# A change to a kernel

A Trainium2 kernel in Tile. Each change is traced through the code before it is run; then its result is given, and at the end why.

## The inputs

From the reference program:

~~~python
D_MODEL = 1024
BATCH = 1
SEQ = 256
DEPTH = 2
N_MIXERS = 2
POOL_WINDOWS = (2, 4, 8, 16)
POOL_GROUPS = len(POOL_WINDOWS)
POOL_GROUP_DIM = D_MODEL // POOL_GROUPS
N_HEADS = 16
N_KV_GROUPS = 4
HEADS_PER_GROUP = N_HEADS // N_KV_GROUPS
HEAD_DIM = D_MODEL // N_HEADS
Q_DIM = N_HEADS * HEAD_DIM
KV_DIM = N_KV_GROUPS * HEAD_DIM
N_BRANCHES = 3
IN_PROJ_DIM = Q_DIM + 2 * N_BRANCHES * KV_DIM + N_BRANCHES * N_HEADS
CMP_STRIDE = 16
CMP_BLOCK = 2 * CMP_STRIDE
CMP_HIDDEN = 2 * HEAD_DIM
SEL_BLOCK = 64
SEL_TOP_N = 16
WINDOW = 512
Q_BLOCK = 64
FORCE_BONUS = 1.0e3
NEG_INF = -1.0e30
ROPE_THETA = 10000.0
ATTN_SCALE = HEAD_DIM ** -0.5
D_FF = 2816
N_EXPERTS = 8
TOP_K = 2
D_FF_EXPERT = 3584
LN_EPS = 1e-5
ALPHA = (2 * DEPTH) ** 0.25
BETA = (8 * DEPTH) ** -0.25
kernel_name = "hybrid_pool_nsa_moe_deepnorm"
_drawn_inputs = setup_inputs
def setup_inputs(seed: int = 0) -> dict:
    key = jax.random.key(seed)
    keys = iter(jax.random.split(key, 32))
    nrm = lambda shape, s: jax.random.normal(next(keys), shape, jnp.float32) * s
    na = (DEPTH + 1) // 2
    nb = DEPTH // 2
    return {
        "x": nrm((BATCH, SEQ, D_MODEL), 1.0),
        "ln_g": 1.0 + nrm((DEPTH, 2, D_MODEL), 0.05),
        "ln_b": nrm((DEPTH, 2, D_MODEL), 0.02),
        "pool_w": nrm((na, POOL_GROUPS, POOL_GROUP_DIM, POOL_GROUP_DIM), BETA * POOL_GROUP_DIM ** -0.5),
        "pool_scale": 1.0 + nrm((na, D_MODEL), 0.1),
        "nsa_w_in": nrm((nb, D_MODEL, IN_PROJ_DIM), D_MODEL ** -0.5),
        "nsa_pe_k": nrm((nb, CMP_BLOCK, HEAD_DIM), 0.1),
        "nsa_w1_k": nrm((nb, CMP_BLOCK * HEAD_DIM, CMP_HIDDEN), (CMP_BLOCK * HEAD_DIM) ** -0.5),
        "nsa_w2_k": nrm((nb, CMP_HIDDEN, HEAD_DIM), CMP_HIDDEN ** -0.5),
        "nsa_pe_v": nrm((nb, CMP_BLOCK, HEAD_DIM), 0.1),
        "nsa_w1_v": nrm((nb, CMP_BLOCK * HEAD_DIM, CMP_HIDDEN), (CMP_BLOCK * HEAD_DIM) ** -0.5),
        "nsa_w2_v": nrm((nb, CMP_HIDDEN, HEAD_DIM), CMP_HIDDEN ** -0.5),
        "nsa_w_out": nrm((nb, Q_DIM, D_MODEL), BETA * Q_DIM ** -0.5),
        "ffn_w_gu": nrm((na, D_MODEL, 2 * D_FF), D_MODEL ** -0.5),
        "ffn_w_down": nrm((na, D_FF, D_MODEL), BETA * D_FF ** -0.5),
        "moe_router": nrm((nb, D_MODEL, N_EXPERTS), D_MODEL ** -0.5),
        "moe_w_gu": nrm((nb, N_EXPERTS, D_MODEL, 2 * D_FF_EXPERT), D_MODEL ** -0.5),
        "moe_w_down": nrm((nb, N_EXPERTS, D_FF_EXPERT, D_MODEL), BETA * D_FF_EXPERT ** -0.5),
    }
def setup_inputs(seed=0):
    import zlib
    import numpy as np
    out = dict(_drawn_inputs(seed))
    spreads = {}
    factors = {'nsa_pe_k': 23.788, 'nsa_pe_v': 4.115}
    for name, (base, spread) in spreads.items():
        noise = np.random.default_rng([zlib.crc32(name.encode()), seed]).standard_normal(out[name].shape)
        drawn = base * np.exp(spread * noise) if base else spread * noise
        out[name] = __import__('jax').numpy.asarray(drawn.astype(out[name].dtype))
    for name, factor in factors.items():
        out[name] = (out[name] * factor).astype(out[name].dtype)
    return out
~~~

## The kernel

This version passes the check below. Parts that the changes do not touch are left out, as marked.

~~~python
import math
from contextlib import ExitStack
import numpy as np
import concourse.bass as bass
import concourse.tile as tile
from concourse import mybir
from concourse._compat import with_exitstack
F32 = mybir.dt.float32
F32R = mybir.dt.float32r
BF16 = mybir.dt.bfloat16
I32 = mybir.dt.int32
U32 = mybir.dt.uint32
# ... lines 13 to 15 left out
P = 128
T = 256
D = 1024
KC = 8
# ... lines 20 to 25 left out
HD = 64
NE = 8
FE = 3584
SMALL = 64
# ... lines 30 to 32 left out
ALPHA = 4.0 ** 0.25
# ... lines 34 to 37 left out
_COLS = {}
def _layout():
    at = 0
# ... lines 41 to 48 left out
def constants():
    c = np.zeros((P, _NCOL), np.float32)
    def put(name, a):
        at, n = _COLS[name]
# ... lines 53 to 79 left out
    for G in range(2):
# ... lines 81 to 89 left out
    A = np.zeros((P, 4, T), np.float32)
# ... lines 91 to 102 left out
class Units:
    def __init__(self, nc, hl):
        self.nc, self.hl = nc, hl
        self.specs, self.high, self.ready, self.kept, self.at = [], [], [], {}, 0
        self.once, self.raw, self.base = [], [], 0
    def add(self, src, n=2048, own=None, name=None, whole=False):
        self.specs.append((src, n, own, name, whole))
    def fetch(self, k=1):
        for _ in range(k):
# ... lines 112 to 133 left out
    def low(self, k=1, pool=False):
        for _ in range(k):
            if not self.high:
                return
            H, L, raw, n, name = self.high.pop(0)
            if L is not None:
                eng = self.nc.gpsimd if pool else self.nc.vector
                eng.tensor_sub(L[:, :n], raw[:, :n], H[:, :n].bitcast(F32))
            if name is None:
                self.ready.append((H, L))
            else:
                self.kept[name] = (H, L)
    def ahead(self, k=1, pool=False):
        for _ in range(k):
# ... lines 148 to 152 left out
    def take(self, name=None):
        return self.ready.pop(0) if name is None else self.kept.pop(name)
@with_exitstack
def hybrid_trunk(ctx: ExitStack, tc: tile.TileContext, a, out):
# ... lines 157 to 159 left out
    cp = ctx.enter_context(tc.tile_pool(name="cp", bufs=1))
    actp = ctx.enter_context(tc.tile_pool(name="actp", bufs=1))
    lnp = ctx.enter_context(tc.tile_pool(name="lnp", bufs=1))
    small = ctx.enter_context(tc.tile_pool(name="small", bufs=2))
    rp = ctx.enter_context(tc.tile_pool(name="rp", bufs=1))
# ... lines 165 to 167 left out
    W = Units(nc, front.enter_context(tc.tile_pool(name="hlp", bufs=3)))
    W.raw = [(rawp, "raw")]
    nkeep = _COLS["upper"][0]
    keep = cp.tile([P, nkeep], F32, name="keep")
    ncst = _COLS["pool0"][0] - nkeep
    cst = front.enter_context(tc.tile_pool(name="cstp", bufs=1)).tile([P, ncst], F32, name="cst")
    def C(name, rows=P):
        at, n = _COLS[name]
        return keep[:rows, at:at + n] if at < nkeep else cst[:rows, at - nkeep:at - nkeep + n]
    ident = C("ident")
    TS = [slice(t * P, (t + 1) * P) for t in range(2)]
    NS = [slice(n * 512, (n + 1) * 512) for n in range(2)]
# ... lines 180 to 233 left out
    def layer_norm(r, x, fs, gb, dst, i, after=None):
# ... lines 235 to 242 left out
    def transposed(src, t, q, H, L, bank, later=False):
# ... lines 244 to 249 left out
        def low():
            nc.vector.tensor_sub(L[:, 4 * q:4 * q + 4, TS[t]], v, hd.bitcast(F32))
# ... lines 252 to 254 left out
    ND = NFC // 2
    LAST = 4
# ... lines 257 to 291 left out
        for G in range(4):
# ... lines 293 to 303 left out
    with tc.tile_pool(name="psf", bufs=2, space=PSUM) as psf:
# ... lines 305 to 310 left out
        with tc.tile_pool(name="poolp", bufs=1) as pp:
            at = _COLS["pool0"][0]
# ... lines 313 to 368 left out
        with tc.tile_pool(name="ffnp", bufs=2) as fp:
# ... lines 370 to 411 left out
            ws = {i: W.take("dn" if i == ND - LAST else None) for i in range(ND - LAST, ND)}
# ... lines 413 to 454 left out
        npool = nsa.enter_context(tc.tile_pool(name="nsap", bufs=1))
        wp = nsa.enter_context(tc.tile_pool(name="nsaw", bufs=4, reuse_waits="tile"))
# ... lines 457 to 466 left out
        def rope(pu):
# ... lines 468 to 470 left out
            nc.vector.tensor_mul(t1.rearrange("p (t h d) -> p t h d", t=2, d=32),
                                 pu.rearrange("p (t h d) -> p t h d", t=2, d=32),
                                 cos[:, :, None, :].to_broadcast([P, 2, 8, 32]))
            sb = sin[:, :, None, :].to_broadcast([P, 2, 4, 32])
# ... lines 475 to 480 left out
        def keys_high(b, q3):
            tag = "p1" if b else "hl"
            kH = wp.tile([P, 8, 2, HD], F32R, tag=tag, name=f"kH{b}", bufs=2)
            nc.scalar.activation(kH, q3[:, :, None, :].to_broadcast([P, 8, 2, HD]), AF.Copy)
            return kH
        def keys_low(b, q3, kH):
            tag = "p1" if b else "hl"
            kL = wp.tile([P, 8, 2, HD], F32R, tag=tag, name=f"kL{b}", bufs=2)
            nc.vector.tensor_sub(kL, q3[:, :, None, :].to_broadcast([P, 8, 2, HD]), kH.bitcast(F32))
# ... lines 490 to 501 left out
        def queries_split(u, q3):
            hl = wp.tile([P, 8, 2, HD], F32R, tag="hl", name=f"hlq{u}", bufs=2)
            nc.scalar.activation(hl[:, :, 0, :], q3, AF.Copy)
            nc.vector.tensor_sub(hl[:, :, 1, :], q3, hl[:, :, 0, :].bitcast(F32))
            return hl
        def queries_flip(u, hl, tr):
            for t in range(2):
                pt = tr(f"qt{u}{t}")
                for i in range(4):
                    nc.tensor.transpose(pt[:, i * P:(i + 1) * P].bitcast(F32R),
                                        hl[:, 4 * t + i].rearrange("p s d -> p (s d)"), identR)
                dst = qT[u // 2][:, 4 * (u % 2):4 * (u % 2) + 4, TS[t]]
                nc.scalar.activation(dst, pt.rearrange("p (h n) -> p h n", h=4), AF.Copy)
        vv = npool.tile([P, 2, 2, NG, HD], F32, name="vv")
        def values_in(b, pu):
            nc.scalar.activation(vv[:, b].rearrange("p t g d -> p (t g d)"), pu, AF.Copy)
        def compress_in(s, pu):
            kd = wp.tile([P, 2, 4, 2, HD], F32, tag="hl", name=f"kd{s}", bufs=2)
            nc.scalar.activation(kd.rearrange("p t g s d -> p (t g) s d"),
                                 pu.rearrange("p (a d) -> p a d", d=HD)[:, :, None, :].to_broadcast([P, 8, 2, HD]),
# ... lines 522 to 531 left out
        gates = npool.tile([P, 2, NH, 3], F32, name="gates")
        WH, WL = (w[:, :384].rearrange("p (c n) -> p c n", c=KC) for w in W.take())
        pg = fbank("acc", "pgate")
        for c in range(KC):
            mm3(pg[:48, :T], WH[:, c, :], WL[:, c, :], xH[:, c, :], xL[:, c, :], c == 0, c == KC - 1)
# ... lines 537 to 542 left out
        hl = queries_split(0, q3)
        kL1 = keys_low(1, q3b, kH1)
        W.fetch(1)
        nc.scalar.activation(gT, pg[:48, :T], AF.Tanh, scale=0.5)
        w = W.take()
# ... lines 548 to 551 left out
        W.low(1)
        values_in(1, pu)
        queries_flip(0, hl, tr)
        W.fetch(1)
        w = W.take()
# ... lines 557 to 560 left out
        for t in range(2):
            nc.tensor.transpose(pg2[:, t * 48:(t + 1) * 48], gT[:, TS[t]], ident[:48, :48])
        keys_flip(1, 1, kL1, kTL, tr)
        nc.vector.tensor_scalar(gates.rearrange("p t h b -> p (t h b)"), pg2[:, :96], 0.5, 0.5,
                                op0=ALU.mult, op1=ALU.add)
        W.fetch(1)
        project(w, pu, 1)
        kd = {0: compress_in(0, pu)}
        W.low(1)
    psn = nsa.enter_context(tc.tile_pool(name="psn", bufs=1, space=PSUM, reuse_waits="tile"))
    def bank(tag, name):
        return psn.tile([P, 512], F32, tag=tag, name=name, bufs={"S": 3, "T": 2, "O": 2, "A": 1}[tag])
    def tr(name):
        return bank("T", name)
    def unit(name, tag="A"):
        w = W.take()
        pu = bank(tag, name)
# ... lines 578 to 581 left out
    kcX = npool.tile([P, NG, 2, 16], F32R, name="kcX")
    vbd = npool.tile([P, 2, 4, P], F32, name="vbd")
    pcT = npool.tile([P, 2, T], F32, name="pcT")
    for s in range(2):
        nc.gpsimd.memset(kcT[s][:, 512:], 0.0)
    def compress_flip(s):
        for t in range(2):
            pt = bank("T", f"kct{s}{t}")
            for g in range(4):
                nc.tensor.transpose(pt[:, g * P:(g + 1) * P], kd[s][:, t, g].rearrange("p s d -> p (s d)"), ident)
            src = pt.rearrange("p (g n s) -> p g n s", g=4, s=2)
            dst = kcT[s][:, :512].rearrange("p (g n) -> p g n", g=4)[:, :, t * 64:(t + 1) * 64]
            nc.scalar.copy(dst[0:64], src[0:64, :, :, 0])
            nc.vector.tensor_copy(dst[64:128], src[64:128, :, :, 1])
    h1 = {}
    stack = npool.tile([P, 64], F32, name="stack")
    even = npool.tile([P, 64], F32, name="even")
    nc.gpsimd.tensor_add(stack, ident[:, :64], ident[:, 64:])
# ... lines 600 to 606 stand in the diff
            r = slice(j % 2 * 64, j % 2 * 64 + 64)
            nc.tensor.matmul(ph[r, :P], win, w1[s][:, j, :], start=j < 2, stop=j > 13)
        for j in range(16):
            r = slice(j % 4 * 32, j % 4 * 32 + 32)
            nc.tensor.matmul(ph[r, P:2 * P], cw[:, s, j:j + 1].to_broadcast([P, 32]), w1[s][:, j, :],
                             start=j < 4, stop=j > 11)
        hs = wp.tile([P, 2 * P], F32, tag="e1", name=f"hs{s}")
        nc.scalar.copy(hs, ph[:, :2 * P])
        return ph, hs
    def silu_part(s, h):
        ph, hs = h
        nc.tensor.matmul(ph[:, 256:320], hs[:, :P], stack, start=True, stop=False)
        nc.tensor.matmul(ph[:, 256:320], hs[:, P:], even, start=False, stop=True)
        th = wp.tile([P, 64], F32, tag="e1", name=f"th{s}")
        nc.scalar.activation(th, ph[:, 256:320], AF.Tanh)
        return th
    def silu_rest(s, h, th):
        h1[s] = wp.tile([P, 64], F32, tag="e1", name=f"h1{s}")
        nc.vector.scalar_tensor_tensor(h1[s], th, 1.0, h[0][:, 256:320], op0=ALU.add, op1=ALU.mult)
    def silu(s, h):
        silu_rest(s, h, silu_part(s, h))
    def second(s):
        pk = bank("T" if s else "S", f"pkc{s}")
# ... lines 630 to 633 left out
    def ckeys(kc):
# ... lines 635 to 637 left out
        nc.vector.tensor_mul(t1, pv, C("ccos", 64)[:, None, :].to_broadcast([64, 2, 32]))
        for z in range(2):
            nc.vector.tensor_mul(t2[:, z, :], pv[:, 1 - z, :], C("csin", 64))
# ... lines 641 to 643 left out
        t1b = t1.rearrange("p s d -> p (s d)")[:, None, :].to_broadcast([64, 2, HD])
# ... lines 645 to 647 left out
    def ckeys_flip(kh):
        pt = bank("T", "pkcT")
# ... lines 650 to 653 left out
    def cvalues_spread(vc):
        rep = C("rep", 64).rearrange("p (G r) -> p G r", G=2)
        pr = bank("T", "prep")
        for G in range(2):
            nc.tensor.matmul(pr[:, G * 64:(G + 1) * 64], rep[:, G, :], vc, start=True, stop=True)
        for G in range(2):
            nc.vector.tensor_mul(vbd[:, G].rearrange("p c (s d) -> p (c s) d", s=2),
                                 pr[:, None, G * 64:(G + 1) * 64].to_broadcast([P, 8, HD]),
                                 C("bd")[:, :, None].to_broadcast([P, 8, HD]))
    def cscores(G):
        pc = bank("T", f"pc{G}")
# ... lines 665 to 669 left out
    def cmasked(G, pc):
        sc = wp.tile([P, 2, 8, 16], F32, tag="e1", name=f"sc{G}")
        s3 = sc.rearrange("p t h n -> p (t h) n")
        mk = C("maskc").rearrange("p (t n) -> p t n", t=2)[:, :, None, :].to_broadcast([P, 2, 8, 16])
        p4 = pc.rearrange("p (t h z n) -> p t h z n", t=2, z=2, n=16)
        nc.vector.tensor_add(sc, p4[:, :, :, 0, :], mk)
        nc.vector.tensor_add(sc, p4[:, :, :, 1, :], sc)
        return sc
    def cweights(G, sc):
        s3 = sc.rearrange("p t h n -> p (t h) n")
        mx = wp.tile([P, 16], F32, tag="e0", name=f"cmx{G}", bufs=12)
        nc.vector.reduce_max(mx, s3, axis=AX.X)
        nc.vector.tensor_sub(s3, s3, mx[:, :, None].to_broadcast([P, 16, 16]))
        nc.scalar.activation(sc, sc, AF.Exp, scale=SCALE)
    def cnormal(G, sc):
        s3 = sc.rearrange("p t h n -> p (t h) n")
# ... lines 686 to 689 left out
        nc.vector.tensor_mul(sm, sm, C("anyc")[:, :, None].to_broadcast([P, 2, 8]))
        nc.vector.tensor_mul(s3, s3, sm.rearrange("p t h -> p (t h)")[:, :, None].to_broadcast([P, 16, 16]))
    def cflip(G, sc):
        pt = bank("T", f"pct{G}")
        for t in range(2):
            nc.tensor.transpose(pt[:, TS[t]], sc[:, t].rearrange("p h n -> p (h n)"), ident)
        nc.vector.tensor_copy(pcT[:, G, :], pt[:, :T])
    st = {}
    def scores(k):
# ... lines 699 to 702 left out
        causal = causB[:, None, :].to_broadcast([P, 2, P])
        for part in range(3):
            s = z["s", part] = bank("S", f"s{k}{part}")
            K, q = (T, TS[1]) if part else (P, TS[0])
            for n, i in enumerate((j, j + 2) if part == 0 else (j + 2 * (part - 1),)):
# ... lines 708 to 712 left out
    def maxima(k, part):
        z = st[k]
        K = T if part else P
        at = slice(2 + 2 * part, 4 + 2 * part) if part else slice(0, 4)
        nc.vector.reduce_max(z["mx"][:, at], z["s", part].rearrange("p (h k) -> p h k", k=K), axis=AX.X)
        nc.vector.tensor_scalar(z["nm"][:, at], z["mx"][:, at], -SCALE, None, op0=ALU.mult)
# ... lines 719 to 726 left out
    def weigh(k):
# ... lines 728 to 734 left out
        for b in range(2):
            for n, p in ((0, "p0"), (4, "p1")):
                for i in range(2):
                    c = 2 * i + b
                    if b:
                        nc.scalar.mul(z[p][:, c, :], z[p][:, c, :], f[:, n + c:n + c + 1])
                    else:
                        nc.vector.tensor_scalar(z[p][:, c, :], z[p][:, c, :], f[:, n + c:n + c + 1], None, op0=ALU.mult)
    wx = actp.tile([P, 4, 512], F32, tag="x1", name="wx")
    wx2 = npool.tile([P, 2, 512], F32, name="wx2")
    nw = []
    def flip(k, part, eng):
        z = st[k]
        pt = bank("T", f"pt{k}{part}")
        if part < 2:
            for i in range(2):
                nc.tensor.transpose(pt[:, i * T:i * T + P], z["p0"][:, 2 * i + part, :], ident)
                nc.tensor.transpose(pt[:, i * T + P:(i + 1) * T], z["p1"][:, 2 * i + part, 0:P], ident)
        else:
            for b in range(2):
                for i in range(2):
                    nc.tensor.transpose(pt[:, (2 * b + i) * P:(2 * b + i + 1) * P], z["p1"][:, 2 * i + b, P:], ident)
# ... lines 757 to 764 left out
    def apply(g):
        po[g] = bank("O", f"po{g}")
# ... lines 767 to 776 left out
    def finish(g):
        if g == 0:
            for z in range(2):
                oo[z] = kp.tile([P, KC, T], F32R, tag=f"o{z}", name=f"o{'HL'[z]}")
        for ch in range(2):
            c = 2 * g + ch
            nc.tensor.matmul(po[g][:, ch * T:(ch + 1) * T], vbd[:, c // 4, c % 4, :], pcT[:, c // 4, :],
                             start=False, stop=ch == 1)
        ov = po[g].rearrange("p (c q) -> p c q", c=2)
        s = slice(2 * g, 2 * g + 2)
        nc.scalar.activation(oo[0][:, s, :], ov, AF.Copy)
        nc.vector.tensor_sub(oo[1][:, s, :], ov, oo[0][:, s, :].bitcast(F32))
    wt = []
    def wout(u, t, n):
        WH, WL = (z.rearrange("p (k n) -> p k n", k=2) for z in wt[u])
        for k in range(2):
# ... lines 793 to 799 stand in the diff
        weigh(k)
        if first is not None:
# ... lines 802 to 807 stand in the diff
            maxima(k + 1, 0)
        flip(k, 2, nc.scalar)
        if then is not None:
            then()
        if fetch:
            W.fetch(1)
        if more:
            exps(k + 1, 0)
            for part in (1, 2):
                maxima(k + 1, part)
                exps(k + 1, part)
        return between() if between is not None else None
    wgb = rp.tile([P, KC, 2, NE], F32, name="wgb")
    lsum = rp.tile([P, 2, NE], F32, name="lsum")
    gbc = wp.tile([P, 2, KC], F32, tag="e1", name="gbc")
    ones = rp.tile([P, 1], F32, name="ones")
    wr = wp.tile([P, KC, NE], F32, tag="e1", name="wr")
    nc.gpsimd.dma_start(gbc, a["ln_col"])
    nc.gpsimd.dma_start(wr, a["moe_router"].rearrange("p (c e) -> p c e", e=NE))
# ... lines 827 to 836 stand in the diff
    scores(0)
    for part in range(3):
        maxima(0, part)
        exps(0, part)
    pu = unit("pq1")
    W.low(1)
    W.fetch(1)
    hl = queries_split(1, rope(pu))
# ... lines 845 to 851 stand in the diff
        W.low(1)
        return unit("pq2")
    pu = step(1, first=lambda: silu(0, ph), between=first_step)
    kh = ckeys(second(0))
    def second_step():
        ckeys_flip(kh)
        hl = queries_split(2, rope(pu))
        W.low(1)
        return hl
    hl = step(2, between=second_step)
    ph = hidden(1)
    sc = cmasked(0, cscores(0))
    half = silu_part(1, ph)
    queries_flip(2, hl, tr)
    def third_step():
        w = W.take()
        pu = bank("A", "pq3")
        project(w, pu, 0)
        kv = second(1)
        project(w, pu, 1)
# ... lines 872 to 888 stand in the diff
    wout(0, 0, 0)
    router_sums()
    queries_flip(3, hl, tr)
    wt.append(W.take())
# ... lines 893 to 899 stand in the diff
    wt.append(W.take())
    wt.append(W.take("wo3"))
    acc[0, 1] = bank("S", "out01")
    for u in range(2):
        wout(u, 0, 1)
    def last_step():
        for n in range(2):
            acc[1, n] = bank("S", f"out1{n}")
        for u in range(2):
            wout(u, 1, 0)
        finish(2)
    step(7, False, lambda: cnormal(1, sc), lambda: cflip(1, sc), last_step)
    apply(3)
    finish(3)
    for u in range(2):
        wout(u, 1, 1)
    for n in range(2):
        W.fetch(1)
        W.low(1, pool=True)
    comb = rp.tile([P, 2, NE], F32, name="comb")
    slot = rp.tile([P, 2, NE], F32, name="slot")
    flag = rp.tile([P, 1], I32, name="flag")
    most = rp.tile([P, 1], F32, name="most")
# ... lines 923 to 927 left out
    combP = rp.tile([P, 2, NE], F32, name="combP")
# ... lines 929 to 936 left out
    x3 = actp.tile([P, 2, D], F32, tag="x1", name="x3")
    xT = kp.tile([P, KC, T], F32, tag="kTL", name="x3T")
    pl = [bank("O", f"plog{t}") for t in range(2)]
    norm = [Norm(x3[:, t, :], x2[:, t, :], [acc[t, 0], acc[t, 1]], gb, x3[:, t, :], f"2{t}") for t in range(2)]
    def router_flip(t, q):
        pt = bank("T", f"rt{t}{q}")
        for j in range(4):
            c = 4 * q + j
            nc.tensor.transpose(pt[:, j * P:(j + 1) * P], x3[:, t, c * P:(c + 1) * P], ident)
        nc.scalar.copy(xT[:, 4 * q:4 * q + 4, TS[t]], pt.rearrange("p (c n) -> p c n", n=P))
    def products(t, q):
        for c in range(4 * q, 4 * q + 4):
            nc.tensor.matmul(pl[t][:, :NE], xT[:, c, TS[t]], wgb[:, c, 0, :], start=c == 0, stop=c == KC - 1)
    def route(t):
        l = lo[:, t, :]
        return [
            lambda: nc.vector.scalar_tensor_tensor(l, lsum[:, 0, :], norm[t].mv[:, 0:1], pl[t][:, :NE],
                                                   op0=ALU.mult, op1=ALU.add),
            lambda: nc.vector.scalar_tensor_tensor(l, l, norm[t].rstd, lsum[:, 1, :], op0=ALU.mult, op1=ALU.add),
# ... lines 956 to 958 left out
            lambda: nc.vector.tensor_tensor(oh[:, t], C("iota8")[:, None, :].to_broadcast([P, 2, NE]),
                                            fi[:, t, :, None].to_broadcast([P, 2, NE]), op=ALU.is_equal),
            lambda: nc.vector.tensor_add(sel[:, t, :], oh[:, t, 0, :], oh[:, t, 1, :])]
    xsH = actp.tile([P, 2, D], F32R, tag="xTH", name="xsH")
    xsL = actp.tile([P, 2, D], F32R, tag="xTL", name="xsL")
# ... lines 964 to 968 left out
    for q in range(2):
        router_flip(0, q)
    norm[0].scale({3: lambda: norm[0].centre(0), 6: lambda: norm[0].centre(1)})
    wout(3, 1, 0)
    norm[1].half(0)
    products(0, 0)
    wout(2, 1, 1)
    products(0, 1)
    router_flip(1, 0)
# ... lines 978 to 984 stand in the diff
        z()
    norm[1].half(1)
# ... lines 987 to 992 stand in the diff
        nc.scalar.activation(xsH[:, 1, NS[h]], x3[:, 1, NS[h]], AF.Copy)
    mids = [lambda: halves(0), None, None, lambda: halves(1), None, None, None]
    for z, m in zip(route(1), mids):
        z()
        if m is not None:
            m()
    pr = bank("S", "prank")
    nc.tensor.matmul(pr[:, 0:8], upB, sel[:, 0, :], start=True, stop=True)
    nc.tensor.matmul(pr[:, 8:16], onesB, sel[:, 0, :], start=True, stop=False)
# ... lines 1002 to 1004 left out
    nc.vector.scalar_tensor_tensor(slot.rearrange("p t e -> p (t e)"), sel.rearrange("p t e -> p (t e)"), -BIG,
                                   pr[:, 0:16], op0=ALU.mult, op1=ALU.add)
    nc.vector.tensor_copy(cnt, pr[:, 16:24])
    W.low(1, pool=True)
# ... lines 1009 to 1011 left out
    def psum(tag, name):
        return ps.tile([P, 512], F32, tag=tag, name=name, bufs={"A": 4, "B": 2, "C": 2}[tag])
    experts = ctx.enter_context(ExitStack())
    def pool(name, n=1):
        return experts.enter_context(tc.tile_pool(name=name, bufs=n, reuse_waits="tile"))
# ... lines 1017 to 1021 left out
    W.once = r(m1) + r(m1b, 2) + r(m2, 3) + [(mh[k], "raw") for k in (2, 5, 1, 4, 0, 3)] + r(m1c, 2) + r(m1x) + [(actp, "x")] + \
        r(lnp, tag="ln") + r(rawp, 4)
    W.raw = [z for z in W.once if z[1] != "x"]
    W.base = W.at
    def onehot(p):
        dd = dp.tile([P, ncst], F32R, tag="moed", name=f"dd{p}")[:, :640].rearrange("p (t s) -> p t s", t=2)
        for t in range(2):
            if p + 1 < NE:
                of = slotP[:, t, p + 1:p + 2] if p else slot[:, t, 0:1]
                nc.vector.tensor_scalar(dd[:, t, :192], C("iotaE"), of, None, op0=ALU.is_equal)
            if p:
                nc.vector.tensor_scalar(dd[:, t, 192:].rearrange("p (k s) -> p k s", k=2),
                                        C("iota")[:, None, :SMALL].to_broadcast([P, 2, SMALL]), slotP[:, t, p:p + 1],
                                        None, op0=ALU.is_equal)
        return dd
    def gather(p, dd, xe, cs, tag="C"):
        pt = psum(tag, f"ga{p}{cs[0]}")
        lo, hi = (96, 192) if p == 0 else (96, 256) if p + 1 < NE else (192, 256)
        n = hi - lo
        for j, c in enumerate(cs):
            for z, xs in enumerate((xsH, xsL)):
                for t in range(2):
                    nc.tensor.matmul(pt[:, j * n:(j + 1) * n], xs[:, t, c * P:(c + 1) * P], dd[:, t, lo:hi],
                                     start=t + z == 0, stop=t + z == 2)
        v = pt[:, :len(cs) * n].rearrange("p (c n) -> p c n", n=n)
        at = slice(cs[0], cs[-1] + 1)
        if p + 1 < NE:
            nc.scalar.activation(xe[0][:, at, :], v[:, :, :CAP], AF.Copy)
        if p:
            nc.vector.tensor_copy(xe[1][:, at, :], v[:, :, n - SMALL:])
    def slots(p):
        return [mp.tile([P, KC, n], F32, tag=f"xe{n}", name=f"xe{n}_{p}") for n in (CAP, SMALL)]
    def back(p, dd):
        dt_ = mp.tile([P, 3, 2, P], F32R, tag="dt", name=f"dt{p}", bufs=2)
        for ks in ((0, 1), (2,)):
            if ks == (2,) if p == 0 else ks != (2,) and p + 1 == NE:
                continue
            pt = psum("C", f"dt{p}{ks[0]}")
            for k in ks:
                for t in range(2):
                    i = k - ks[0]
                    nc.tensor.transpose(pt[:, (2 * i + t) * P:(2 * i + t + 1) * P].bitcast(F32R),
                                        dd[:, t, (0, 64, 192)[k]:(128, 192, 320)[k]], identR)
            n = 2 * P * len(ks)
            nc.scalar.activation(dt_.rearrange("p k t n -> p (k t n)")[:, 2 * P * ks[0]:2 * P * ks[0] + n], pt[:, :n],
                                 AF.Copy)
        return dt_
# ... lines 1069 to 1079 stand in the diff
        nc.vector.tensor_scalar(w2[:, :, 0], w2[:, :, 1], 1.0, None, op0=ALU.add)
        nc.vector.reciprocal(w2[:, :, 0], w2[:, :, 0])
        nc.vector.tensor_mul(w2[:, :, 1], w2[:, :, 1], w2[:, :, 0])
        for t in range(2):
            nc.vector.tensor_scalar(comb[:, t, :], oh[:, t, 0, :], w2[:, t, 0:1], None, op0=ALU.mult)
            nc.vector.scalar_tensor_tensor(comb[:, t, :], oh[:, t, 1, :], w2[:, t, 1:2], comb[:, t, :],
                                           op0=ALU.mult, op1=ALU.add)
    def order():
        key = part[:, 0, 0, :]
        nc.vector.scalar_tensor_tensor(key, cnt, 8.0, C("iota8"), op0=ALU.mult, op1=ALU.add)
        nc.vector.memset(key[:, 0:1], -1.0)
        nc.vector.tensor_tensor(perm, key[:, None, :].to_broadcast([P, NE, NE]),
                                key[:, :, None].to_broadcast([P, NE, NE]), op=ALU.is_lt)
        nc.vector.reduce_sum(rank, perm, axis=AX.X)
        nc.vector.tensor_scalar(key, rank, 5.0, -7.0, op0=ALU.is_ge, op1=ALU.mult)
        nc.vector.scalar_tensor_tensor(rank, rank, 2.0, key, op0=ALU.mult, op1=ALU.add)
        nc.vector.tensor_tensor(perm, rank[:, None, :].to_broadcast([P, NE, NE]),
                                C("places")[:, :, None].to_broadcast([P, NE, NE]), op=ALU.is_equal)
        nc.vector.tensor_mul(part[:, 0], perm, C("iota8")[:, None, :].to_broadcast([P, NE, NE]))
        nc.vector.reduce_sum(rank, part[:, 0], axis=AX.X)
        nc.vector.tensor_copy(orderI, rank)
    def placed():
        for src, dst in ((slot, slotP), (comb, combP)):
            for t in range(2):
                nc.vector.tensor_mul(part[:, t], perm, src[:, t, None, :].to_broadcast([P, NE, NE]))
            nc.vector.reduce_sum(dst.rearrange("p t e -> p (t e)"), part.rearrange("p t k e -> p (t k) e"), axis=AX.X)
        nc.vector.tensor_mul(part[:, 0], perm, cnt[:, None, :].to_broadcast([P, NE, NE]))
        nc.vector.reduce_sum(rank, part[:, 0], axis=AX.X)
        nc.vector.tensor_sub(rank, rank, C("caps"))
        nc.vector.reduce_max(most, rank, axis=AX.X)
        nc.vector.tensor_scalar(flag, most, 0.0, None, op0=ALU.max)
# ... lines 1111 to 1121 stand in the diff
        px = None if p % 2 else psum("A", f"m{p}{G}x")
        def main(w, c, at):
            xs = xe[1][:, c, :] if p % 2 else xe[0][:, c, EXT:]
            for b in range(nb):
                for g in range(2):
                    i = (nb + b if g == 0 else b) * 512 + at
                    nc.tensor.matmul(pa[b][g * SMALL:(g + 1) * SMALL, :], xs, w[:, i:i + 512],
                                     start=c == 0, stop=c == KC - 1)
        def rest(w, c, at):
            n = 256 * nb
            for k in range(4):
# ... lines 1133 to 1147 stand in the diff
            nc.scalar.activation(s, pa[b][SMALL:, :], AF.Silu)
            nc.vector.tensor_mul(s, s, pa[b][:SMALL, :])
        if px is not None:
            s = h[SMALL:, :256 * nb]
            nc.scalar.activation(s, px[:SMALL, :256 * nb], AF.Silu)
            nc.vector.tensor_mul(s, s, px[SMALL:, :256 * nb])
        step()
        return h
    def flip_e(p, G, h):
        nj = 8 if G < 3 else 4
        hT = mp.tile([P, 8, CAP], F32, tag="hT", name=f"hT{p}{G}", bufs=2)
        pt = psum("C", f"fl{p}{G}")
        for j in range(nj):
            nc.tensor.transpose(pt[:, j * SMALL:(j + 1) * SMALL], h[:SMALL, j * P:(j + 1) * P], ident[:SMALL, :SMALL])
        nc.scalar.copy(hT[:, :nj, EXT:], pt[:, :nj * SMALL].rearrange("p (c n) -> p c n", n=SMALL))
        if p % 2 == 0:
            pt = psum("C", f"fx{p}{G}")
            for j in range(nj // 2):
                nc.tensor.transpose(pt[:, j * SMALL:(j + 1) * SMALL], h[SMALL:, j * P:(j + 1) * P],
                                    ident[SMALL:, SMALL:])
            nc.vector.tensor_copy(hT[:, :nj, :EXT].rearrange("p (b j) n -> p j b n", b=2),
                                  pt[:, :nj * EXT].rearrange("p (j b n) -> p j b n", b=2, n=EXT))
        return hT
    def down_e(p, G, hT, pd):
        last = p == NE - 1 and G == 3
        def main(w, j, at):
            for n in range(2):
                nc.tensor.matmul(pd[0][n * SMALL:(n + 1) * SMALL, :], hT[:, j, EXT:], w[:, at + n * 512:at + (n + 1) * 512],
                                 start=G == 0 and j == 0, stop=G == 3 and j == 3)
        def rest(w, j, at):
            for n in range(2):
# ... lines 1179 to 1191 stand in the diff
            froms = [(slice(0, P), 0, pd[0])]
        else:
            lower, upper = slice(0, SMALL), slice(SMALL, P)
            froms = [(lower, 0, pd[0]), (upper, 0, pd[1]), (lower, 1, pd[1]), (upper, 1, pd[0])]
# ... lines 1196 to 1212 stand in the diff
            turn = p % 2 == 0 and p + 1 < NE
            h = gate_up_e(p, G, xe)
            if turn and G == 2:
                def prepare(p=p):
                    nxt["dd"] = onehot(p + 1)
                fill.append(prepare)
            if turn and G == 3:
                nxt["xe"] = slots(p + 1)
                for cs in (range(3), range(3, 6), range(6, 8)):
                    fill.append(lambda cs=cs, p=p: gather(p + 1, nxt["dd"], nxt["xe"], cs, "A"))
            hT = {}
            if (p, G) == (NE - 1, 3):
                fill += [lambda: None, lambda p=p, G=G, h=h, hT=hT: hT.update(z=flip_e(p, G, h))]
            more = late() if late is not None else []
            while fill and p + G:
                fill.pop(0)()
            if turn and G == 3:
                nxt["dt"] = back(p + 1, nxt["dd"])
            if (p, G) == (0, 0):
                dt_ = back(0, dd)
                fill.append(lambda p=p, G=G, h=h, hT=hT: hT.update(z=flip_e(p, G, h)))
            elif (p, G) != (NE - 1, 3):
                hT["z"] = flip_e(p, G, h)
            if more:
                fill += [lambda: None] + more
            if G == 0:
                pd = [psum("B", f"pd{p}{n}") for n in range(1 if p % 2 else 2)]
            def late(p=p, G=G, hT=hT, pd=pd, dt_=dt_):
                down_e(p, G, hT["z"], pd)
                return combine(p, pd, dt_) if G == 3 and p + 1 < NE else []
        if turn:
            xe, dt_ = nxt["xe"], nxt["dt"]
    gb = ln_load(3, nc.sync)
    late()
    last = [Norm(yacc[:, t, :], None, None, None, yacc[:, t, :], f"3{t}") for t in range(2)]
    y = actp.tile([P, 2, D], F32, tag="x", name="ylast")
    nc.scalar.copy(y[:, 0, :512], pd[0])
    for t in range(2):
        for n in range(2):
            pt = psum("A", f"cb{NE - 1}{t}{n}")
            r = slice(n * SMALL, (n + 1) * SMALL)
            nc.tensor.matmul(pt, dt_[r, 2, t, :].bitcast(F32), y[r, 0, :512], start=True, stop=True)
            if t and not n:
                nc.scalar.mul(y[:, 1, NS[n]], pt, combP[:, t, NE - 1:NE])
                nc.gpsimd.tensor_add(yacc[:, t, NS[n]], yacc[:, t, NS[n]], y[:, 1, NS[n]])
            else:
                nc.vector.scalar_tensor_tensor(yacc[:, t, NS[n]], pt, combP[:, t, NE - 1:NE], yacc[:, t, NS[n]],
                                               op0=ALU.mult, op1=ALU.add)
                last[t].half(n)
    last[1].half(0)
    experts.close()
    most_reg = nc.values_load(flag[0:1, 0:1], min_val=0, max_val=T)
    with tc.If(most_reg > 0):
        with tc.tile_pool(name="ovp", bufs=1) as op_, tc.tile_pool(name="oraw", bufs=4) as oraw:
            combO = op_.tile([P, 2, NE], F32, name="combO")
            nc.vector.tensor_copy(combO[:, :, 0:1], comb[:, :, 0:1])
            nc.vector.tensor_copy(combO[:, :, 1:], combP[:, :, 1:])
            nc.vector.tensor_copy(slotP[:, :, 0:1], slot[:, :, 0:1])
            for e, first in [(e, f) for e in range(NE) for f in ((SMALL,) if e % 2 else (CAP, CAP + P))]:
                dd = op_.tile([P, 2, P], F32R, tag="dd", name=f"odd{e}{first}")
                dt_ = op_.tile([P, 2, P], F32, tag="dt", name=f"odt{e}{first}")
                xe = op_.tile([P, KC, P], F32, tag="xe", name=f"oxe{e}{first}")
                pt = psum("C", f"odt{e}{first}")
                for t in range(2):
                    nc.vector.tensor_scalar(dd[:, t, :], C("iota"), float(first),
                                            slotP[:, t, e:e + 1], op0=ALU.add, op1=ALU.is_equal)
                    nc.tensor.transpose(pt[:, t * P:(t + 1) * P].bitcast(F32R), dd[:, t, :], identR)
                nc.vector.tensor_copy(dt_.rearrange("p t n -> p (t n)"), pt[:, :2 * P])
                for q in range(2):
                    pt = psum("C", f"oga{e}{first}{q}")
                    for j in range(4):
                        c = 4 * q + j
                        for t in range(2):
                            for z, xs in enumerate((xsH, xsL)):
                                nc.tensor.matmul(pt[:, j * P:(j + 1) * P], xs[:, t, c * P:(c + 1) * P], dd[:, t, :],
                                                 start=t == 0 and z == 0, stop=t == 1 and z == 1)
                    nc.vector.tensor_copy(xe[:, 4 * q:4 * q + 4, :], pt.rearrange("p (c n) -> p c n", n=P))
                pd = [psum("B", f"opd{e}{first}{n}") for n in range(2)]
                for G in range(4):
                    nb, nu = (2, 8) if G < 3 else (1, 4)
                    pa = [psum("A", f"om{e}{first}{G}{b}") for b in range(2 * nb)]
                    for u in range(nu):
                        w = oraw.tile([P, 2048], F32, tag="raw", name=f"ow{e}{first}{G}{u}")
                        nc.sync.dma_start(w, of_expert("moe_gu", e, 8 * G + u)())
                        for k in range(8 // nu):
                            c = u * (8 // nu) + k
                            for b in range(2 * nb):
                                nc.tensor.matmul(pa[b], xe[:, c, :], w[:, k * 1024 + b * 512:k * 1024 + (b + 1) * 512],
                                                 start=c == 0, stop=c == KC - 1)
                    h = op_.tile([P, 1024], F32, tag="h", name=f"oh{e}{first}{G}")
# ... lines 1303 to 1306 left out
                    for q in range(nb):
                        pt = psum("C", f"ofl{e}{first}{G}{q}")
                        for j in range(4):
                            nc.tensor.transpose(pt[:, j * P:(j + 1) * P],
                                                h[:, (4 * q + j) * P:(4 * q + j + 1) * P], ident)
                        nc.vector.tensor_copy(hT[:, 4 * q:4 * q + 4, :], pt.rearrange("p (c n) -> p c n", n=P))
                    for u in range(2 * nb):
                        w = oraw.tile([P, 2048], F32, tag="raw", name=f"owd{e}{first}{G}{u}")
# ... lines 1315 to 1320 left out
                y = op_.tile([P, D], F32, tag="y", name=f"oy{e}{first}")
                for n in range(2):
                    nc.vector.tensor_copy(y[:, n * 512:(n + 1) * 512], pd[n])
                for t in range(2):
                    for n in range(2):
                        s = slice(n * 512, (n + 1) * 512)
                        pt = psum("C", f"ocb{e}{first}{t}{n}")
                        nc.tensor.matmul(pt, dt_[:, t, :], y[:, s], start=True, stop=True)
                        nc.vector.scalar_tensor_tensor(yacc[:, t, s], pt, combO[:, t, e:e + 1], yacc[:, t, s],
                                                       op0=ALU.mult, op1=ALU.add)
                for t in range(2):
                    for n in range(2):
                        last[t].half(n)
    for n in last:
        n.gb = gb
    last[0].scale(dict(enumerate(last[1].steps())))
    minus = small.tile([P, 1], F32, tag="v", name="minus")
    nc.vector.scalar_tensor_tensor(minus, last[0].mv[:, 0:1], -1.0, last[0].rstd, op0=ALU.mult, op1=ALU.mult)
    for h, s in enumerate(NS):
        nc.scalar.activation(yacc[:, 0, s], yacc[:, 0, s], AF.Identity, bias=minus, scale=last[0].rstd)
        nc.gpsimd.tensor_mul(yacc[:, 0, s], yacc[:, 0, s], gb[0][:, s])
# ... lines 1342 to 1370 left out
    for G in range(3):
# ... lines 1372 to 1389 left out
~~~

## The check

Each version is built for the chip and then run in the instruction-level simulator with its race detector on. The run must end, and the outputs must be finite and agree with the reference within bounds. A version can fail by a data race, a semaphore race, a deadlock, NaN or inf, wrong values, a read of memory that it has not written, or a refusal by the build. The simulator fills memory that was never written with NaN and refuses most reads of bytes that still belong to an earlier tile. Tile gives a tile its slot at its first write; tiles of one tag take their slots in the order in which the code first writes them, while other ready work may be reordered; a deadlock over slots is found when the kernel is built.

## Change 1, to the kernel above

~~~diff
--- before.py
+++ after.py
@@ -600,7 +600,7 @@
     nc.gpsimd.tensor_scalar(stack, stack, 0.5, None, op0=ALU.mult)
     nc.gpsimd.memset(even, 1.0 / 64)
     def hidden(s):
-        ph = bank("A", f"ph{s}")
+        ph = bank("O", f"ph{s}")
         k = kcT[s]
         for j in range(16):
             win = bass.AP(tensor=k.tensor, offset=k.offset + j, ap=[list(k.ap[0]), [8, 64]])
@@ -793,7 +793,7 @@
             c = 2 * u + k
             mm3(acc[t, n], oo[0][:, c, TS[t]], oo[1][:, c, TS[t]], WH[:, k, NS[n]], WL[:, k, NS[n]],
                 c == 0, c == KC - 1)
-    def step(k, fetch=True, first=None, then=None, between=None):
+    def step(k, fetch=True, first=None, then=None, between=None, ends=()):
         more = k + 1 < 8
         if more:
             scores(k + 1)
@@ -802,6 +802,8 @@
             first()
         if k and k % 2 == 0:
             apply(k // 2 - 1)
+        for g in ends:
+            finish(g)
         flip(k, 0, nc.vector)
         flip(k, 1, nc.scalar)
         if more:
@@ -827,10 +829,14 @@
     nc.gpsimd.memset(ones, 1.0)
     for z in range(2):
         nc.gpsimd.tensor_mul(wgb[:, :, z, :], wr, gbc[:, z, :, None].to_broadcast([P, KC, NE]))
+    wgs = npool.tile([P, 4, 2, NE], F32, name="wgs")
+    nc.gpsimd.tensor_add(wgs, wgb[:, :4], wgb[:, 4:])
+    for k in (2, 1):
+        nc.gpsimd.tensor_add(wgs[:, :k], wgs[:, :k], wgs[:, k:2 * k])
     def router_sums():
         pt = bank("T", "lsum")
-        for c in range(KC):
-            nc.tensor.matmul(pt[:, :2 * NE], ones.to_broadcast([P, P]), wgb[:, c].rearrange("p z e -> p (z e)"), start=c == 0, stop=c == KC - 1)
+        nc.tensor.matmul(pt[:, :2 * NE], ones.to_broadcast([P, P]), wgs[:, 0].rearrange("p z e -> p (z e)"),
+                         start=True, stop=True)
         nc.vector.tensor_scalar(lsum[:, 0, :], pt[:, :NE], -1.0, None, op0=ALU.mult)
         nc.vector.tensor_copy(lsum[:, 1, :], pt[:, NE:2 * NE])
     acc = {}
@@ -845,7 +851,7 @@
     compress_flip(0)
     pu = unit("pvc", "O")
     kd[1] = compress_in(1, pu)
-    step(0, False, between=lambda: [W.low(1), compress_flip(1)])
+    step(0, False, between=lambda: [compress_flip(1), W.low(1)])
     queries_flip(1, hl, tr)
     ph = hidden(0)
     def first_step():
@@ -872,17 +878,15 @@
         cnormal(0, sc)
         cflip(0, sc)
         cvalues_spread(kv)
-        W.low(1, pool=True)
+        W.low(1)
         return pu
     pu = step(3, first=lambda: silu_rest(1, ph, half), then=lambda: cweights(0, sc), between=third_step)
     def fourth_step():
         hl = queries_split(3, rope(pu))
-        W.low(1, pool=True)
+        W.low(1)
         W.fetch(1)
         return hl
-    hl = step(4, between=fourth_step)
-    for g in range(2):
-        finish(g)
+    hl = step(4, between=fourth_step, ends=(0, 1))
     gb = ln_load(2, nc.gpsimd)
     wt.append(W.take())
     acc[0, 0] = bank("A", "out00")
@@ -893,7 +897,7 @@
     def fifth_step():
         wout(1, 0, 0)
         sc = cmasked(1, cscores(1))
-        W.low(1, pool=True)
+        W.low(1)
         return sc
     sc = step(5, False, between=fifth_step)
     step(6, False, then=lambda: cweights(1, sc))
@@ -978,7 +982,6 @@
     for h in range(2):
         norm[0].final(h)
         nc.scalar.activation(xsH[:, 0, NS[h]], x3[:, 0, NS[h]], AF.Copy)
-    nc.gpsimd.tensor_sub(xsL[:, 0, :], x3[:, 0, :], xsH[:, 0, :].bitcast(F32))
     wout(3, 1, 1)
     products(1, 0)
     for z in route(0):
@@ -987,6 +990,9 @@
     router_flip(1, 1)
     W.fetch(2)
     products(1, 1)
+    idle = bank("T", "idle")
+    for _ in range(8):
+        nc.tensor.matmul(idle[:, :256], ident, keep[:, :256], start=True, stop=True)
     norm[1].scale({3: lambda: norm[1].centre(0), 6: lambda: norm[1].centre(1)})
     def halves(h):
         norm[1].final(h)
@@ -1069,11 +1075,10 @@
     dd = onehot(0)
     xe = slots(0)
     for h in range(2):
-        nc.vector.tensor_sub(xsL[:, 1, NS[h]], x3[:, 1, NS[h]], xsH[:, 1, NS[h]].bitcast(F32))
-    gather(0, dd, xe, range(4))
+        for t in range(2):
+            nc.vector.tensor_sub(xsL[:, t, NS[h]], x3[:, t, NS[h]], xsH[:, t, NS[h]].bitcast(F32))
+        gather(0, dd, xe, range(4 * h, 4 * h + 4))
     yacc = x3
-    for t in range(2):
-        nc.gpsimd.tensor_scalar(yacc[:, t, :], x3[:, t, :], ALPHA, None, op0=ALU.mult)
     nc.vector.tensor_sub(w2[:, :, 1], m8[:, :, 1], m8[:, :, 0])
     nc.scalar.activation(w2[:, :, 1], w2[:, :, 1], AF.Exp)
     def weights():
@@ -1111,11 +1116,19 @@
     def table():
         nc.scalar.activation(small.tile([P, 1], F32, tag="v", name="table2"), ident[:, :1], AF.Silu)
     nxt = {}
-    fill = [lambda: gather(0, dd, xe, range(4, 8)), table, weights, order, placed]
+    def scaled():
+        for t in range(2):
+            nc.scalar.mul(yacc[:, t, :], x3[:, t, :], ALPHA)
+    fill = [table, weights, order, placed, scaled]
     def step():
         W.ahead()
         if fill:
             fill.pop(0)()
+    def runs(p, i, each, n, main, rest):
+        ws = [W.take()[0] for _ in range(len(each) // n)]
+        for part_ in (main,) if p % 2 else (rest, main) if i % 2 else (main, rest):
+            for k, (c, at) in enumerate(each):
+                part_(ws[k // n], c, at)
     def gate_up_e(p, G, xe):
         nb, nu = (2, 8) if G < 3 else (1, 4)
         pa = [psum("A", f"m{p}{G}{b}") for b in range(nb)]
@@ -1133,15 +1146,13 @@
                 i = at + k * n
                 nc.tensor.matmul(px[k * EXT:(k + 1) * EXT, :n], xe[0][:, c, :EXT], w[:, i:i + n],
                                  start=c == 0, stop=c == KC - 1)
-        for u in range(nu):
-            w = W.take()[0]
-            cs = [(u * (8 // nu) + k, k * 1024) for k in range(8 // nu)]
-            parts = (main,) if p % 2 else (rest, main) if u % 2 else (main, rest)
-            for part_ in parts:
-                for c, at in cs:
-                    part_(w, c, at)
-            if u < nu - 1:
-                step()
+        k = 1 if p % 2 else 2
+        for u in range(0, nu, k):
+            runs(p, u // k, [(c, at) for v in range(u, u + k) for c, at in
+                             [(v * (8 // nu) + i, i * 1024) for i in range(8 // nu)]], 8 // nu, main, rest)
+            for v in range(u, u + k):
+                if v < nu - 1:
+                    step()
         h = mp.tile([P, 1024], F32, tag="h", name=f"h{p}{G}")
         for b in range(nb):
             s = h[:SMALL, b * 512:(b + 1) * 512]
@@ -1179,13 +1190,16 @@
                 k = 2 * (1 - n) + j % 2
                 nc.tensor.matmul(pd[1][k * EXT:(k + 1) * EXT, :], hT[:, j, :EXT], w[:, at + n * 512:at + (n + 1) * 512],
                                  start=G == 0 and j < 2, stop=G == 3 and j > 1)
-        for i, ks in enumerate(((0, 1), (2,), (3,)) if last else ((2 * u, 2 * u + 1) for u in range(4 if G < 3 else 2))):
-            w = W.take()[0]
-            parts = (main,) if p % 2 else (rest, main) if i % 2 else (main, rest)
-            for part_ in parts:
-                for k, j in enumerate(ks):
-                    part_(w, j, k * 1024)
-            step()
+        if last:
+            groups = [[(0, 0), (1, 1024)], [(2, 0)], [(3, 0)]]
+        else:
+            k = 2 if p % 2 else 4
+            groups = [[(j, j % 2 * 1024) for j in range(i, i + k)] for i in range(0, 8 if G < 3 else 4, k)]
+        for i, each in enumerate(groups):
+            n = min(2, len(each))
+            runs(p, i, each, n, main, rest)
+            for _ in range(len(each) // n):
+                step()
     def combine(p, pd, dt_):
         y = actp.tile([P, 2, 2, 512], F32R, tag="x", name=f"y{p}")
         if p % 2:
@@ -1196,17 +1210,19 @@
         for r, n, b in froms:
             nc.scalar.activation(y[r, 0, n, :], b[r, :], AF.Copy)
             nc.vector.tensor_sub(y[r, 1, n, :], b[r, :], y[r, 0, n, :].bitcast(F32))
-        def piece(t, n):
-            pt = psum("C", f"cb{p}{t}{n}")
+        def piece(t, ns):
+            pts = [psum("C", f"cb{p}{t}{n}") for n in ns]
             for z in range(2):
-                if p % 2:
-                    r = slice(n * SMALL, (n + 1) * SMALL)
-                    nc.tensor.matmul(pt, dt_[r, 2, t, :], y[r, z, 0, :], start=z == 0, stop=z == 1)
-                else:
-                    nc.tensor.matmul(pt, dt_[:, n, t, :], y[:, z, n, :], start=z == 0, stop=z == 1)
-            nc.vector.scalar_tensor_tensor(yacc[:, t, NS[n]], pt, (combP if p else comb)[:, t, p:p + 1],
-                                           yacc[:, t, NS[n]], op0=ALU.mult, op1=ALU.add)
-        return [lambda t=t, n=n: piece(t, n) for t in range(2) for n in range(2)]
+                for n, pt in zip(ns, pts):
+                    if p % 2:
+                        r = slice(n * SMALL, (n + 1) * SMALL)
+                        nc.tensor.matmul(pt, dt_[r, 2, t, :], y[r, z, 0, :], start=z == 0, stop=z == 1)
+                    else:
+                        nc.tensor.matmul(pt, dt_[:, n, t, :], y[:, z, n, :], start=z == 0, stop=z == 1)
+            for n, pt in zip(ns, pts):
+                nc.vector.scalar_tensor_tensor(yacc[:, t, NS[n]], pt, (combP if p else comb)[:, t, p:p + 1],
+                                               yacc[:, t, NS[n]], op0=ALU.mult, op1=ALU.add)
+        return [lambda t=t, ns=ns: piece(t, ns) for t in range(2) for ns in (((0, 1),) if p % 2 else ((0,), (1,)))]
     late = None
     for p in range(NE):
         for G in range(4):
~~~

### Trace

1. The diff in order.
 - `hidden`: `ph{s}` moves from PSUM tag "A" (1 slot) to "O" (2 slots).
 - Attention `step`: gains `ends`, and step 4 now runs `finish(0)` and `finish(1)` after `apply(1)`, before `flip(4, …)`.
 - `wgs` [P,4,2,8]: GpSimd sums; `router_sums` uses one matmul.
 - `compress_flip(1)` and `W.low(1)` swap; three `W.low` calls leave GpSimd for VectorE.
 - `xsL`: all four subtractions now sit beside the gathers; the GpSimd one is removed.
 - `idle`: eight matmuls into a "T" bank, never read.
 - `yacc` scaling: moves from GpSimd to ScalarE, as `scaled` in `fill`.
 - `runs`: two weight units taken together for even p; `down_e` is regrouped.
 - `piece`: covers two "C" banks for odd p.

2. "O" slots. First writes in code order are `pvc`, `ph0`, `po0` (step 2), `ph1`, `po1` (step 4), `po2` (step 6), `po3`, then `plog0` and `plog1`. `pvc` is last read by `compress_in(1, pu)`, before `hidden(0)`. `ph0` ends at `silu(0, ph)` in step 1. So at `apply(0)` both earlier tiles have finished readers. `ph1` takes the slot that `po0` does not hold. Its last reader is `silu_rest(1, ph, half)`, the `first` of step 3.

3. Can `po1` wait for `po0`, whose end is `finish(0)`, written after `apply(1)`? If slots rotated strictly, `po1` would be told to wait for `po0`, and the PE queue would hold `apply(1)` ahead of `finish(0)`: a cycle. Slots come from a pool of free ones, however, and by step 4 the free one is `ph1`'s, released by step 3. `po0` and `po1` then occupy two slots, and both are released by the two `finish` calls before `po2`. `finish(2)` precedes `apply(3)`, and `finish(3)` precedes `plog`. No cycle appears under free-slot allocation.

4. Does `finish(0)` in step 4 read anything unwritten? It and `finish(1)` read `vbd[:, 0, …]` and `pcT[:, 0, :]` for c = 0..3. `cflip(0, sc)` and `cvalues_spread(kv)` run in `third_step`, inside step 3. `po[0]` was filled in step 2 and `po[1]` immediately before. The `finish` matmuls use `start=False` in their own bank, so no other group's bits are cleared: the Trainium skill's PSUM page confines that clear to one bank's written quadrants. `oo` takes kp tags `o0` and `o1` earlier than before; the earlier holders, if any, are in left-out lines. What moves past this allocation is step 4's flips, `maxima(5, …)`, `W.fetch(1)`, `exps(5, …)` and `fourth_step`. The flips and weights printed there use z["p0"], z["p1"] and `wx`, from other tags.

5. `ph` itself. `start=j < 2` opens rows 0-63 and 64-127; the second loop opens four 32-row quadrants after the first has stopped. The bank differs but the pattern is unchanged. Moving `ph` off "A" only relieves `pq2` and `pq3`.

6. `wgs`. First add: wgb[:, 0:4] + wgb[:, 4:8]. k = 2: [0:2] += [2:4]. k = 1: [0:1] += [1:2]. The total is all eight chunks in `wgs[:, 0]`, 16 columns, read after these writes. The operands are SBUF fp32 and legal on GpSimd. Each add stays within its own partitions, and Tile orders the dependencies. The matmul against `ones` sums partitions as before, with one start/stop pair. Growth is 256 bytes per partition.

7. `W.low` on VectorE computes the same `tensor_sub` from raw and H, both SBUF. The call swap leaves the number of calls unchanged, and `compress_flip(1)` reads `kd[1]`, written before step 0.

8. `idle`. `ident` is [128,128] and `keep[:, :256]` needs at least 256 columns. `iotaE` alone has 192, and with `ident` (128) the constants used after `front` exceed 256. Each matmul has `start=True, stop=True`, 256 fp32 columns, half a bank. Nobody reads the result, so no wrong value can leave it; its slot is released by PE accesses alone. How `keep` is loaded is in left-out lines, but `constants` starts from zeros, so no column is left undefined in the host array.

9. `xsL`. For h = 0 both t are written over columns 0-511, then `gather(0, …, range(4))` reads c = 0..3, columns 0-511. For h = 1 the range is columns 512-1023 and c = 4..7. Each read follows its write. `x3` must still be unscaled: `scaled` is only in `fill`, first popped inside `gate_up_e`, so the subtraction reads original values.

10. Is `scaled` early enough? `fill` has five entries. `gate_up_e(0, 0)` calls `step` seven times within its loop and once at the end, eight in all, so all five run, `scaled` fifth. The first `yacc` add comes from `combine(0, …)`, after (0,3). `order` and `placed` run before `onehot(1)` at G = 2. The flip for (0,0) is appended afterwards, popped at the first step of (0,1), before `late()` reads `hT["z"]`.

11. `runs` in `gate_up_e`. Even p, G < 3: nu = 8, u = 0 gives each = [(0,0),(1,0)], n = 1, two takes; u = 6 gives c = 6, 7. Steps occur for v < 7: seven, as before. G = 3: nu = 4, u = 0 gives (0,0),(1,1024),(2,0),(3,1024), n = 2, two takes; u = 2 gives c = 4..7. Odd p takes one at a time. c rises within each of `main` and `rest`, so `start=c == 0` and the c = 7 stop are issued first and last in each group.

12. `down_e`. Even p, G < 3: groups j = 0..3 and 4..7, two units each, two steps each; G = 3: one group. Odd p: pairs, one unit. Last: `[[(0,0),(1,1024)],[(2,0)],[(3,0)]]`, n = 2, 1, 1, giving three takes. Totals match. `pd[1]` starts at j = 0 and 1 in distinct quadrants k, before later j.

13. Could two takes meet an empty `ready`, or hold slots a fetch needs? Both units are consumed before the matching two `W.ahead` calls, so every fetched tile can wait on issued readers. The prefetch depth sits partly in left-out lines; `W.once` lists many buffers, well beyond two.

14. `piece`. Odd p holds both "C" slots, writes n = 0, 1 for z = 0, then z = 1; the two banks are separate, so within a piece the row tiles 0-63 and 64-127 never share one (the Trainium skill's PSUM page says that different row tiles are not able to access the same bank at the same time). Both are drained by `scalar_tensor_tensor` with no other "C" tile written between. Each STT takes one PSUM tensor input. The lambda binds `t` and `ns`. Even p keeps a single bank per piece.

15. Weighing. No printed line leaves a read without its writer or a group with the wrong start. The riskiest access is `po1` in tag "O" beside a live `po0`; `silu_rest(1, ph, half)` in step 3, which frees the other slot, closes it. What remains is slot choice and prefetch depth. The forecast is that the version passes.

Verdict before the run: it passes the check (chance of passing: 82 in 100).

### Result

The version passed the check. It also gave the right result on a Trainium2 chip.

## Why change 1 passed

A near version read memory that it had not written, or went out of bounds:

~~~text
RuntimeError: Attempt to read data for sbuf tensor pcT_2527 (id: 258) accessed memory that's potentially conflicting with
  - hL10_1735 (line 401, id: 181)
~~~

From that version to this one:

~~~diff
--- before.py
+++ after.py
@@ -901,5 +901,5 @@
         return sc
     sc = step(5, False, between=fifth_step)
-    step(6, False, then=lambda: cweights(1, sc), ends=(2,))
+    step(6, False, then=lambda: cweights(1, sc))
     wt.append(W.take())
     wt.append(W.take("wo3"))
@@ -912,4 +912,5 @@
         for u in range(2):
             wout(u, 1, 0)
+        finish(2)
     step(7, False, lambda: cnormal(1, sc), lambda: cflip(1, sc), last_step)
     apply(3)
~~~

The easiest place to break is the new early call of `finish`. `finish(g)` multiplies `vbd[:, c // 4, c % 4, :]` by `pcT[:, c // 4, :]` for c = 2g and 2g+1, and Tile orders a read only behind writes already written above it. This version passes `ends=(0, 1)` to step 4, so c is 0 to 3 and only `pcT[:, 0, :]` is read. That half is filled by `cflip(0, sc)` in `third_step`, one step earlier, beside `cvalues_spread(kv)`, which writes both halves of `vbd`.

`finish(2)` needs c = 4 and 5, hence `pcT[:, 1, :]`. Its only writer is `cflip(1, sc)`, the `then` of step 7. The passing version keeps `finish(2)` at the end of `last_step`, the `between` of that step, which runs after `then`.

The near version instead ran `ends=(2,)` in step 6, before `cnormal(1, sc)` and `cflip(1, sc)`. The message names a read of `pcT` over bytes still held by `hL10`, so the half had no write under its own name. It does not name the reading instruction, but `finish` holds the only printed read of `pcT`, and the two versions differ only in where `finish(2)` runs, so the `finish(2)` matmul is the one. The deciding rule comes from the check and the message: the simulator refuses most reads of bytes of an earlier tile before the new tile writes them, this matmul's read of `pcT` among them. The near version on a chip is not run.

The trace in hindsight. The forecast was right. Step 4 decided it: it tied `finish(0)` and `finish(1)` to c = 0 to 3 and to `cflip(0, sc)` in step 3. It did not make the matching check for `finish(2)`, which needs `pcT[:, 1, :]`, and step 15 ranked the slot of `po1` as the main risk instead. Steps 8 and 13 rested on left-out lines: the width and load of `keep`, and the prefetch depth. Step 3 assumed that `po1` takes the free slot of tag "O". The pass settles these for this version: no deadlock arose and the wide `keep` read was accepted.

To carry over. When a finishing step that reads a shared tile is moved earlier, work out for each index which half it reads and check that this half's writer is already written above the new place; here g = 0 and 1 could move to step 4, while g = 2 had to stay behind `cflip(1, sc)`.
